# A change to a kernel

A Trainium2 kernel in raw Bass. Each change is traced through the code before it is run; then its result is given, and at the end why.

## The inputs

From the reference program:

~~~python
D_MODEL = 1024
BATCH = 1
SEQ = 256
DEPTH = 1
HEAD_DIM = 64
DIFF_WIDTH = D_MODEL // 2
DIFF_V_DIM = 2 * HEAD_DIM
N_DIFF_HEADS = DIFF_WIDTH // DIFF_V_DIM
MOBA_WIDTH = D_MODEL - DIFF_WIDTH
N_MOBA_HEADS = MOBA_WIDTH // HEAD_DIM
MIX_WIDTH = DIFF_WIDTH + MOBA_WIDTH
DQ_COLS = N_DIFF_HEADS * 2 * HEAD_DIM
DK_COLS = N_DIFF_HEADS * 2 * HEAD_DIM
DV_COLS = N_DIFF_HEADS * DIFF_V_DIM
MQ_COLS = N_MOBA_HEADS * HEAD_DIM
MK_COLS = N_MOBA_HEADS * HEAD_DIM
MV_COLS = N_MOBA_HEADS * HEAD_DIM
IN_WIDTH = DQ_COLS + DK_COLS + DV_COLS + MQ_COLS + MK_COLS + MV_COLS
Q_BLOCK = 128
MOBA_Q_BLOCK = 64
MOBA_BLOCK = 256
MOBA_TOPK = 3
N_BUCKETS = 32
MAX_DISTANCE = 128
N_BIAS_HEADS = N_DIFF_HEADS + N_MOBA_HEADS
N_GROUPS = 4
EXPERTS_PER_GROUP = 8
N_EXPERTS = N_GROUPS * EXPERTS_PER_GROUP
EXPERT_TOPK = 2
EXPERT_FF = D_MODEL // 2
EPS = 1e-6
NEG = -1e30
kernel_name = "hymba_diff_moba_hmoe_block"
_drawn_inputs = setup_inputs
def setup_inputs(seed: int = 0) -> dict:
    key = jax.random.key(seed)
    ks = jax.random.split(key, 24)
    f32 = jnp.float32
    nrm = lambda k, shape, s: jax.random.normal(k, shape, f32) * s
    gain = lambda k, shape: 1.0 + 0.05 * jax.random.normal(k, shape, f32)
    d = D_MODEL
    return {
        "x": nrm(ks[0], (BATCH, SEQ, d), 1.0),
        "c": nrm(ks[1], (BATCH, d), 1.0),
        "w_ada": nrm(ks[2], (DEPTH, d, 6 * d), 0.5 * d ** -0.5),
        "b_ada": nrm(ks[3], (DEPTH, 6 * d), 0.01),
        "pre_mix_gain": gain(ks[4], (DEPTH, d)),
        "post_mix_gain": gain(ks[5], (DEPTH, d)),
        "pre_ffn_gain": gain(ks[6], (DEPTH, d)),
        "post_ffn_gain": gain(ks[7], (DEPTH, d)),
        "w_in": nrm(ks[8], (DEPTH, d, IN_WIDTH), d ** -0.5),
        "lambda_q1": nrm(ks[9], (DEPTH, HEAD_DIM), 0.1),
        "lambda_k1": nrm(ks[10], (DEPTH, HEAD_DIM), 0.1),
        "lambda_q2": nrm(ks[11], (DEPTH, HEAD_DIM), 0.1),
        "lambda_k2": nrm(ks[12], (DEPTH, HEAD_DIM), 0.1),
        "diff_head_gain": gain(ks[13], (DEPTH, DIFF_V_DIM)),
        "w_out": nrm(ks[14], (DEPTH, MIX_WIDTH, d), MIX_WIDTH ** -0.5),
        "rel_bias": nrm(ks[15], (N_BUCKETS, N_BIAS_HEADS), 0.5),
        "w_group": nrm(ks[16], (DEPTH, d, N_GROUPS), d ** -0.5),
        "b_group": nrm(ks[17], (DEPTH, N_GROUPS), 0.01),
        "w_expert": nrm(ks[18], (DEPTH, d, N_EXPERTS), d ** -0.5),
        "b_expert": nrm(ks[19], (DEPTH, N_EXPERTS), 0.01),
        "w_gate": nrm(ks[20], (DEPTH, N_EXPERTS, d, EXPERT_FF), d ** -0.5),
        "w_up": nrm(ks[21], (DEPTH, N_EXPERTS, d, EXPERT_FF), d ** -0.5),
        "w_down": nrm(ks[22], (DEPTH, N_EXPERTS, EXPERT_FF, d), EXPERT_FF ** -0.5),
    }
def setup_inputs(seed=0):
    import zlib
    import numpy as np
    out = dict(_drawn_inputs(seed))
    spreads = {}
    factors = {'post_ffn_gain': 4.15,
     'lambda_q1': 8.0,
     'lambda_k1': 2.767,
     'b_group': 3.262,
     'b_expert': 2.959}
    for name, (base, spread) in spreads.items():
        noise = np.random.default_rng([zlib.crc32(name.encode()), seed]).standard_normal(out[name].shape)
        drawn = base * np.exp(spread * noise) if base else spread * noise
        out[name] = jnp.asarray(drawn.astype(out[name].dtype))
    for name, factor in factors.items():
        out[name] = (out[name] * factor).astype(out[name].dtype)
    return out
~~~

## The kernel

This version passes the check below. Parts that the changes do not touch are left out, as marked.

~~~python
import math
from contextlib import ExitStack
import concourse.bass as bass
from concourse import mybir
P = 128
SEQ, D = 256, 1024
TT = SEQ // P
DC = D // P
HEAD = 64
N_DIFF, N_MOBA = 4, 8
N_BIAS = N_DIFF + N_MOBA
PAIRS = N_DIFF + N_MOBA // 2
N_BUCKETS, MAX_DISTANCE = 32, 128
N_GROUPS, PER_GROUP = 4, 8
N_EXPERTS = N_GROUPS * PER_GROUP
FF = D // 2
FC = FF // P
EPS, NEG = 1e-6, -1e30
LAMBDA_INIT = 0.8 - 0.6 * math.exp(-0.3 * 0)
UW = 2048
RING = 12
AHEAD = 2
UPE = 6
SPLITS = 4
SLOTS = 64
PASSES = SEQ // SLOTS
def prologue_units():
    units = [("ada", 0, k) for k in range(DC)]
    ada2 = [("ada", a, k) for a in (1, 2) for k in range(DC)]
    for b in range(6):
        units += [("win", b, 0), ("win", b, 1)]
        n = 3 if b < 4 else 2
        units += ada2[:n]
        ada2 = ada2[n:]
    return units + [("wout", u, 0) for u in range(4)]
UNITS = prologue_units()
BASE = len(UNITS)
UNIT_AT = {u: n for n, u in enumerate(UNITS)}
def on_tensor(unit):
    return unit[0] == "ada" and unit[1] == 0 and unit[2] % 2 == 1
ADA_ORDER = [u for u in UNITS if u[0] == "ada" and not on_tensor(u)]
FIRST_ADA = DC // 2
def slot_of(n):
    return n % RING
def uses_of(n):
    return n // RING + 1
def buckets():
    exact = N_BUCKETS // 2
    def bucket(d):
        if d < exact:
            return d
        return min(exact + int(math.log(d / exact) / math.log(MAX_DISTANCE / exact) * (N_BUCKETS - exact)),
                   N_BUCKETS - 1)
# ... lines 54 to 60 left out
def build(nc, x, c, w_ada, b_ada, pre_mix_gain, post_mix_gain, pre_ffn_gain, post_ffn_gain, w_in,
# ... lines 62 to 64 left out
    ALU, ACT, AX = mybir.AluOpType, mybir.ActivationFunctionType, mybir.AxisListType
    ctx = ExitStack()
    with ctx:
        def sb(name, shape, dt=f32, at=ctx):
            return at.enter_context(nc.sbuf_tensor(name, shape, dt))
        def sem(name):
            return ctx.enter_context(nc.semaphore(name))
        W, WL = [], []
        for slot in range(RING):
            with nc.sbuf_tensor(f"W{slot}", [P, UW], f32) as w:
                W.append(w)
            WL.append(sb(f"WL{slot}", [P, UW], f32r))
        X = sb("X", [P, TT, D])
        Hn = sb("Hn", [P, TT, D])
        G2 = sb("G2", [P, D])
# ... lines 80 to 83 left out
        before = sb("before", [P, P])
# ... lines 85 to 88 left out
        st = sb("st", [P, 64])
# ... lines 90 to 93 left out
        LE = N_EXPERTS + 1
        PG = sb("PG", [P, LE, 2, TT])
# ... lines 96 to 103 left out
        S = sb("S", [P, 2, 2, 3 * P], at=early)
        PT = sb("PT", [P, 2, 3 * P], at=early)
# ... lines 106 to 111 left out
        MOD = sb("MOD", [P, 6 * D], at=early)
# ... lines 113 to 115 left out
        sq = MOD[:, 0:D]
        diag = MOD[:, D:2 * D].rearrange("p (n q) -> p n q", n=N_DIFF * TT)
        WH = sb("WH", [P, SPLITS, UW], f32r)
        H3 = sb("H3", [P, 3, TT, D], bf16)
        GU = sb("GU", [P, 2 * FF])
        XT = sb("XT", [P, DC, 2, SLOTS], f32r)
        SG = sb("SG", [P, FC * SLOTS])
        HID = sb("HID", [P, FC, SLOTS])
        HT = sb("HT", [P, FC, 2, SLOTS], f32r)
        YH = sb("YH", [P, D], f32r)
        YL = sb("YL", [P, D], f32r)
        OH = sb("OH", [P, 2, TT, 2 * SLOTS], bf16)
        OG = sb("OG", [P, 2, TT, 2 * SLOTS])
        ST = sb("ST", [P, 2, SEQ], f32r)
        gcol = sb("gcol", [P, 2])
        junk = W[0][:, 0:D]
        PS = ctx.enter_context(nc.psum_tensor("PS", [P, 8, 512], f32))
        OUT = PS[:, 0:4, :].rearrange("p (t n) f -> p t (n f)", t=TT)
        ACC = PS[:, 4:8, :].rearrange("p (t n) f -> p t (n f)", t=TT)
        line_dram = nc.dram_tensor("line_dram", [N_BIAS, 3 * P], f32).ap()
# ... lines 136 to 142 left out
        stat_sq, stat_std, stat_inv = sem("stat_sq"), sem("stat_std"), sem("stat_inv")
        h_ready, hT_mm, hT_ready = sem("h_ready"), sem("hT_mm"), sem("hT_ready")
# ... lines 145 to 149 left out
        out_mm, x2_ready, logit_mm, dve_step = (sem(n) for n in ("out_mm", "x2_ready", "logit_mm", "dve_step"))
# ... lines 151 to 160 left out
        cur_ready, pass_shift, final_row, stored = sem("cur_ready"), sem("pass_shift"), sem("final_row"), sem("stored")
        gained, warm = sem("gained"), sem("warm")
        block = ctx.enter_context(nc.Block())
        def projection_bank(b, half):
            return 2 * (b % 2) + half if b < 3 else half
        def value_bank(g):
            return 6 + g % 2 if g < N_DIFF else 6
        def output_chunk(g):
            return g if g < N_DIFF else 4 + g
        def by_pairs(eng, pair):
            pair(0)
            with eng.Fori(1, N_EXPERTS // 2) as i:
                pair(i)
        def all_passes(eng, one_pass):
            one_pass(0)
            most = eng.value_load(maxcnt[0:1, 0:1], min_val=0, max_val=SEQ)
            for p in range(1, PASSES):
                with eng.If(most > SLOTS * p):
                    one_pass(p)
        def experts_before(i, odd, p):
            return i * 2 + (odd + N_EXPERTS * p)
        def units_before(i, odd, p, u):
            return i * (2 * UPE) + (UPE * odd + u + N_EXPERTS * UPE * p)
        def turn_in_pass(i, odd):
            return odd if isinstance(i, int) else 2
        def ahead(i, odd, u, p):
            return isinstance(i, int) and odd == 0 and u < SPLITS and p == 0
        def ring_slot(odd, u):
            return slot_of(BASE + UPE * odd + u)
        def unit_source(e, u):
            if u < 4:
                w = (w_gate, w_up)[u // 2]
                v = w.rearrange("l e (h k p) f -> h (l e) p k f", p=P, h=2)[u % 2]
            else:
                v = w_down.rearrange("l e (h k p) f -> h (l e) p k f", p=P, h=2)[u - 4]
            return v[bass.ds(e, 1)].rearrange("a p k f -> p (a k) f")
        @block.sync
        def _(sp):
            def load(n, source):
                k = source.shape[1]
                sp.dma_start(W[slot_of(n)][:].rearrange("p (k f) -> p k f", k=k), source).then_inc(unit_in[slot_of(n)], 16)
            def wait_reader(n):
                kind, a, b = UNITS[n]
                if on_tensor(UNITS[n]):
                    sp.wait_ge(ada_mm, b // 2 + 1)
                elif kind == "ada":
                    sp.wait_ge(ada_used, ADA_ORDER.index(UNITS[n]) + 1)
                elif kind == "win":
                    sp.wait_ge(win_used, 2 * (a + 1))
                else:
                    sp.wait_ge(out_mm, TT)
            for n, (kind, a, b) in enumerate(UNITS):
                if n >= RING:
                    wait_reader(n - RING)
                elif n >= AHEAD:
                    sp.wait_ge(unit_in[n - AHEAD], 16)
                if kind == "ada":
                    load(n, w_ada[0, b * P:(b + 1) * P, a * UW:(a + 1) * UW].rearrange("p (k f) -> p k f", k=1))
                elif kind == "win":
                    load(n, w_in[0].rearrange("(h k p) n -> h p k n", h=2, p=P)[b][:, :, a * 512:(a + 1) * 512])
                else:
                    load(n, w_out[0].rearrange("(h k p) n -> h p k n", h=4, p=P)[a])
            def stream(p):
                first = 32 * p * UPE
                for u in range(2 * UPE):
                    if p == 0:
                        wait_reader(BASE + u - RING)
                    else:
                        sp.wait_ge(split_used, first + u + 1 - RING)
                    load(BASE + first + u, unit_source(u // UPE, u % UPE))
                with sp.Fori(1, N_EXPERTS // 2) as i:
                    for u in range(2 * UPE):
                        sp.wait_ge(split_used, i * (2 * UPE) + (first + u + 1 - RING))
                        load(BASE + u, unit_source(i * 2 + u // UPE, u % UPE))
            stream(0)
            sp.wait_ge(placed, 1)
            most = sp.value_load(maxcnt[0:1, 0:1], min_val=0, max_val=SEQ)
            for p in range(1, PASSES):
                with sp.If(most > SLOTS * p):
                    stream(p)
            out_v = out[0].rearrange("(t p) d -> p t d", p=P)
            for part in range(2 * TT):
                t, cols = part // 2, slice(part % 2 * 512, part % 2 * 512 + 512)
                sp.wait_ge(final_row, part + 1)
                sp.dma_start(out_v[:, t, cols], Hn[:, t, cols]).then_inc(stored, 16)
            sp.wait_ge(stored, 16 * 2 * TT)
        @block.gpsimd
        def _(pool):
# ... lines 249 to 259 left out
            nc.gpsimd.iota(num32[:], pattern=[[0, TT], [1, N_EXPERTS]], base=-64, channel_multiplier=0,
                           allow_small_or_imprecise_dtypes=True).then_inc(consts, 1)
            nc.gpsimd.memset(MOD[:, 2 * D:], 0.0).then_inc(rest_zero, 1)
            nc.gpsimd.memset(line[:], NEG).then_inc(pool_step, 1)
            pool.wait_ge(pool_step, 2)
            pool.wait_ge(tab_in, 16)
            spread = buckets()
            for lo, hi, b in spread:
                nc.gpsimd.tensor_scalar(line[:, 255 - hi:256 - lo], ones[0:N_BIAS, 0:1].to_broadcast([N_BIAS, hi - lo + 1]),
                                        tabT[:, b:b + 1], None, ALU.mult).then_inc(table_set, 1)
            pool.wait_ge(table_set, len(spread))
            pool.dma_start(line_dram, line[:]).then_inc(line_out, 16)
# ... lines 272 to 275 left out
            nc.gpsimd.tensor_copy(ident16[:], ident[:]).then_inc(consts, 1)
            nc.gpsimd.tensor_tensor(stack2[:], ident[:, 0:SLOTS], ident[:, SLOTS:P], ALU.add).then_inc(consts, 1)
            pool.wait_ge(inv_rms, 1)
            n = N_DIFF * TT
            nc.gpsimd.tensor_tensor(diag, ident[:].rearrange("p (o q) -> p o q", o=1).to_broadcast([P, n, P]),
                                    st[:, 56:56 + n].rearrange("p (n o) -> p n o", o=1).to_broadcast([P, n, P]),
                                    ALU.mult).then_inc(diag_ready, 1)
            pool.wait_ge(gain_in, 48)
            pool.wait_ge(mod_row, 2)
            nc.gpsimd.tensor_tensor(MOD[:, 2 * D:3 * D], MOD[:, 2 * D:3 * D], gain[:, 1, :], ALU.mult).then_inc(gained, 1)
            pool.wait_ge(mod_row, 4)
            nc.gpsimd.tensor_tensor(MOD[:, 4 * D:5 * D], MOD[:, 4 * D:5 * D], gain[:, 2, :], ALU.mult).then_inc(gained, 1)
            pool.wait_ge(mod_row, 5)
            nc.gpsimd.tensor_tensor(G2[:], G2[:], MOD[:, 5 * D:], ALU.mult).then_inc(gained, 1)
            def column(e, buf):
                nc.gpsimd.tensor_copy(cur[:, buf, :, :], PG[:, bass.ds(e, 1), :, :].rearrange("p e a t -> p (e a) t")).then_inc(cur_ready, 1)
            def prepare(e, buf, m, n):
                pool.wait_ge(cur_ready, m)
                if not isinstance(n, int) or n:
                    pool.wait_ge(onehot_ready, n * (2 * TT))
                column(e + 1, 1 - buf)
                for t in range(TT):
                    nc.gpsimd.tensor_scalar(OH[:, buf, t, :], slot_no[:], cur[:, buf, 0, t:t + 1], None,
                                            ALU.is_equal).then_inc(onehot_ready, 1)
                for t in range(TT):
                    nc.gpsimd.tensor_scalar(OG[:, buf, t, :], slot_no[:], cur[:, buf, 0, t:t + 1],
                                            cur[:, buf, 1, t:t + 1], ALU.is_equal, ALU.mult).then_inc(onehot_ready, 1)
            def one_pass(p):
                at = (N_EXPERTS + 1) * p
# ... lines 305 to 320 left out
        def _(act):
            def broadcast(row, n):
                return bass.AP(row.tensor, row.offset, [[0, P], [1, n]])
            with nc.allow_non_contiguous_dma(reason="small columns"):
                act.dma_start(cT[:], c.rearrange("b (k p) -> p (b k)", p=P)).then_inc(c_in, 16)
                act.dma_start(tabT[:], rel_bias.rearrange("b h -> h b")).then_inc(tab_in, 16)
                act.wait_ge(mod_zero, 1)
                act.dma_start(MOD[0:1, 0:2 * D], b_ada[:, 0:2 * D]).then_inc(ada_b_in, 16)
                act.dma_start(X[:], x[0].rearrange("(t p) d -> p t d", p=P)).then_inc(x_in, 16)
                act.dma_start(gain[:, 0, :], broadcast(pre_mix_gain, D)).then_inc(pre_gain_in, 16)
                act.wait_ge(c_in, 16)
                nc.scalar.activation(cS[:], cT[:], ACT.Silu).then_inc(c_silu, 1)
                act.wait_ge(rest_zero, 1)
                act.dma_start(MOD[0:1, 2 * D:], b_ada[:, 2 * D:]).then_inc(ada_b_rest, 16)
            def root_mean(n, source, squares):
                nc.scalar.activation(squares, source, ACT.Square, accum_out=st[:, n:n + 1]).then_inc(stat_sq, 1)
                act.wait_ge(stat_sq, n + 1)
                nc.scalar.activation(st[:, n:n + 1], st[:, n:n + 1], ACT.Sqrt, bias=epsb[:], scale=1.0 / D).then_inc(stat_std, 1)
            act.wait_ge(x_in, 16)
            act.wait_ge(consts, 1)
            for t in range(TT):
                root_mean(t, X[:, t, :], Hn[:, t, :])
            act.wait_ge(ada_mm, DC // 2)
            nc.scalar.copy(MOD[:, 0:D], PS[:, 0:2, :].rearrange("p b f -> p (b f)")).then_inc(mod_row, 1)
            def bias_matrix(b):
                act.wait_ge(toe_mm, b + 1)
                nc.scalar.copy(toe[:, 2 * b:2 * b + 2, :], PS[:, 4 + b % 4, :].rearrange("p (h j) -> p h j", h=2)).then_inc(toe_ready, 1)
# ... lines 348 to 353 left out
            def projection(half):
                b, h = half // 2, half % 2
                act.wait_ge(win_used, half + 1)
                bank = PS[:, projection_bank(b, h), :]
                if b in (2, 5):
                    nc.scalar.copy(Hn[:, h, (b // 3) * 512:(b // 3) * 512 + 512], bank).then_inc(proj_ready, 1)
                else:
                    chunk = {0: 0, 1: 4, 3: 8, 4: 12}[b] + 2 * h
                    nc.scalar.mul(qkT[:, chunk:chunk + 2, :], bank.rearrange("p (s t) -> p s t", t=SEQ),
                                  HEAD ** -0.5 if b in (0, 3) else 1.0).then_inc(proj_ready, 1)
            def exps(g):
                act.wait_ge(negmax, 2 * (g + 1))
                for m in range(2):
                    for t, cols in ((0, slice(0, P)), (1, slice(P, 3 * P))):
                        col = 16 + 8 * (g % 2) + 2 * t + m
                        nc.scalar.activation(S[:, g % 2, m, cols], S[:, g % 2, m, cols], ACT.Exp,
                                             bias=st[:, col:col + 1],
                                             accum_out=st[:, col + 4:col + 5]).then_inc(exp_ready, 1)
            def transposed(g):
                act.wait_ge(pt_mm, g + 1)
                if g:
                    act.wait_ge(pv_mm, g)
                maps = 1 if g < N_DIFF else 2
                nc.scalar.copy(PT[:, 0:maps, :], PS[:, 4:4 + maps, 0:3 * P]).then_inc(pt_ready, 1)
            def outputs(g):
                act.wait_ge(pv_mm, g + 1)
                y = PS[:, value_bank(g), 0:SEQ]
                nc.scalar.copy(qkT[:, output_chunk(g), :], y).then_inc(y_ready, 1)
                if g < N_DIFF:
                    nc.scalar.activation(sq[:, g * SEQ:(g + 1) * SEQ], y, ACT.Square).then_inc(y_ready, 1)
            with nc.allow_non_contiguous_dma(reason="small columns"):
                for n, row in enumerate((lambda_q1, lambda_q2, lambda_k1, lambda_k2)):
# ... lines 386 to 388 left out
                act.dma_start(gain[:, 2, :], broadcast(pre_ffn_gain, D)).then_inc(gain_in, 16)
                act.dma_start(G2[:], broadcast(post_ffn_gain, D)).then_inc(gain_in, 16)
                act.dma_start(wr[:, :, 0:N_GROUPS], w_group[0].rearrange("(k p) n -> p k n", p=P)).then_inc(router_in, 16)
                act.dma_start(wr[:, :, N_GROUPS:], w_expert[0].rearrange("(k p) n -> p k n", p=P)).then_inc(router_in, 16)
# ... lines 393 to 402 left out
            act.wait_ge(lam_sum, 1)
            nc.scalar.activation(st[:, 10:12], st[:, 8:10], ACT.Exp).then_inc(lam_exp, 1)
            exps(0)
            for j in range(6):
# ... lines 407 to 415 left out
            for g in range(N_DIFF, PAIRS):
                transposed(g)
                if g == 4:
                    exps(5)
                if g + 2 < PAIRS:
                    exps(g + 2)
                if g == 4:
                    act.wait_ge(sq_mm, 1)
                    nc.scalar.activation(st[:, 56:64], PS[:, 7, 0:N_DIFF * TT], ACT.Sqrt, bias=epsb[:],
                                         scale=1.0 / (2 * HEAD)).then_inc(rms_ready, 1)
                part = g - 2
                act.wait_ge(mod_mm, part - 1)
                into = MOD[:, part * D:(part + 1) * D]
                if part == 4:
                    nc.scalar.activation(into, PS[:, 0:2, :].rearrange("p b f -> p (b f)"), ACT.Identity,
                                         bias=ones[:, 0:1]).then_inc(mod_row, 1)
                else:
                    nc.scalar.copy(into, PS[:, 0:2, :].rearrange("p b f -> p (b f)")).then_inc(mod_row, 1)
                outputs(g)
            nc.scalar.activation(st[:, 14:15], epsb[:], ACT.Sqrt).then_inc(warm, 1)
            act.wait_ge(pv_mm, PAIRS)
            act.wait_ge(gained, 3)
            for u in range(SPLITS):
                act.wait_ge(unit_in[ring_slot(0, u)], 16 * uses_of(BASE + u))
                nc.scalar.copy(WH[:, u, :], W[ring_slot(0, u)][:]).then_inc(hi_ready, 1)
            def h2_transposed(t):
                for g in (2 * t, 2 * t + 1):
                    act.wait_ge(hT_mm, 4 + g + 1)
                    nc.scalar.copy(hT[:, 4 * (g % 2):4 * (g % 2) + 4, t * P:(t + 1) * P],
                                   PS[:, 4 + g, :].rearrange("p (k t) -> p k t", k=4)).then_inc(hT_ready, 1)
            for t in range(TT):
                act.wait_ge(out_mm, t + 1)
                root_mean(2 + 2 * t, OUT[:, t, :], Hn[:, t, :])
                if t:
                    h2_transposed(0)
                act.wait_ge(x2_ready, t + 1)
                root_mean(3 + 2 * t, X[:, t, :], Hn[:, t, :])
            h2_transposed(1)
            for part in range(2):
                for t in range(TT):
                    if part:
                        act.wait_ge(rest_ready, t + 1)
                    nc.scalar.copy(H3[:, part, t, :], Hn[:, t, :]).then_inc(part_ready, 1)
            act.wait_ge(group_sub, 1)
            nc.scalar.activation(rt[:, 0, :, 0:N_GROUPS], rt[:, 0, :, 0:N_GROUPS], ACT.Exp).then_inc(group_exp, 1)
            act.wait_ge(pair_sub, 1)
            nc.scalar.activation(st[:, 44:46], st[:, 44:46], ACT.Exp).then_inc(pair_exp, 1)
            act.wait_ge(pos_mm, 1)
            def one_pass(p):
                def split_high(i, odd, u):
                    if ahead(i, odd, u, p):
                        return
                    n = units_before(i, odd, p, u)
                    ready = 16 * uses_of(BASE + UPE * odd + u) + 16 * (N_EXPERTS // 2) * p
                    act.wait_ge(unit_in[ring_slot(odd, u)], i * 16 + ready)
                    if turn_in_pass(i, odd) or u >= SPLITS or p:
                        act.wait_ge(split_used, n + (1 - SPLITS))
                    nc.scalar.copy(WH[:, (UPE * odd + u) % SPLITS, :], W[ring_slot(odd, u)][:]).then_inc(hi_ready, 1)
                def output_high(buf, units):
                    act.wait_ge(split_used, units)
                    nc.scalar.mul(YH[:], PS[:, 2:4, :].rearrange("p b f -> p (b f)"),
                                  gcol[:, buf:buf + 1]).then_inc(yh_ready, 1)
                def tokens(n):
                    act.wait_ge(gather_mm, n + 1)
                    nc.scalar.copy(XT[:, :, 0, :], PS[:, 2, :].rearrange("p (k s) -> p k s", k=DC)).then_inc(xh_ready, 1)
                def gate_up(n):
                    act.wait_ge(split_used, n * UPE + 4)
                    nc.scalar.copy(GU[:], PS[:, 0:2, :].rearrange("p b f -> p (b f)")).then_inc(gu_read, 1)
                def silu(n):
                    act.wait_ge(gt_mm, n + 1)
                    nc.scalar.activation(SG[:], PS[:, 0, 0:FC * SLOTS], ACT.Silu).then_inc(silu_ready, 1)
                def slots(n, buf, used):
                    act.wait_ge(prep_mm, n + 1)
                    if used:
                        act.wait_ge(scat_mm, n - 1)
                    nc.scalar.copy(ST[:, buf, :], PS[:, 1, :].bitcast(bf16)[:, 0:SEQ]).then_inc(scatT_ready, 1)
                    nc.scalar.copy(gcol[:, buf:buf + 1], PS[:, 1, SEQ:SEQ + 1]).then_inc(scatT_ready, 1)
# ... lines 493 to 512 left out
                silu(end - 1)
                nc.scalar.activation(st[:, 14:15], epsb[:], ACT.Sqrt).then_inc(warm, 1)
                output_high(1, UPE * end)
                act.wait_ge(scat_mm, end)
# ... lines 517 to 521 left out
        def _(dve):
            steps = [0]
            def link(ins):
                steps[0] += 1
                ins.then_inc(dve_step, 1)
                dve.wait_ge(dve_step, steps[0])
            def ada(n):
                _, a, k = ADA_ORDER[n]
                at = UNIT_AT[ADA_ORDER[n]]
                dve.wait_ge(unit_in[slot_of(at)], 16 * uses_of(at))
                if n:
                    dve.wait_ge(ada_used, n)
                m = MOD[:, a * UW:(a + 1) * UW]
                nc.vector.scalar_tensor_tensor(m, W[slot_of(at)][:, :], cS[:, k:k + 1], m,
                                               ALU.mult, ALU.add).then_inc(ada_used, 1)
            nc.vector.memset(MOD[:, 0:2 * D], 0.0).then_inc(mod_zero, 1)
            dve.wait_ge(c_silu, 1)
            nc.vector.tensor_copy(cSb, cS[:].rearrange("p (k two) -> p k two", two=2)[:, :, 1:2].to_broadcast([P, DC // 2, P])).then_inc(cs_ready, 1)
# ... lines 540 to 542 left out
            def inverse(n):
                dve.wait_ge(stat_std, n + 1)
                nc.vector.reciprocal(st[:, 48 + n:49 + n], st[:, n:n + 1]).then_inc(stat_inv, 1)
            def modulate(t, scale, shift, n):
                dve.wait_ge(stat_inv, n + 1)
                link(nc.vector.scalar_tensor_tensor(Hn[:, t, :], X[:, t, :], st[:, 48 + n:49 + n], scale, ALU.mult, ALU.mult))
                nc.vector.tensor_tensor(Hn[:, t, :], Hn[:, t, :], shift, ALU.add).then_inc(h_ready, 1)
            inverse(0)
            inverse(1)
# ... lines 552 to 562 left out
            link(nc.vector.tensor_tensor(lams[:, 0:2, :], lams[:, 0:2, :], lams[:, 2:4, :], ALU.mult))
            nc.vector.tensor_reduce(st[:, 8:10], lams[:, 0:2, :], AX.X, ALU.add).then_inc(lam_sum, 1)
            dve.wait_ge(lam_exp, 1)
            link(nc.vector.tensor_tensor(st[:, 12:13], st[:, 11:12], st[:, 10:11], ALU.subtract))
# ... lines 567 to 570 left out
            def scores(g):
# ... lines 572 to 575 left out
                for t, cols, j in ((0, slice(0, P), slice(P, 2 * P)), (1, slice(P, 3 * P), slice(0, 2 * P))):
                    if g < N_DIFF:
                        bias = toe[:, g:g + 1, j].to_broadcast([P, 2, j.stop - j.start])
                    else:
                        h = N_DIFF + 2 * (g - N_DIFF)
                        bias = toe[:, h:h + 2, j]
                    nc.vector.tensor_tensor(S[:, g % 2, :, cols], PS[:, 2:4, cols], bias, ALU.add).then_inc(score_read, 1)
                for t, cols in ((0, slice(0, P)), (1, slice(P, 3 * P))):
                    dve.wait_ge(score_read, 2 * g + 1 + t)
                    nc.vector.tensor_reduce(st[:, s0 + 2 * t:s0 + 2 * t + 2], S[:, g % 2, :, cols], AX.X, ALU.max,
                                            negate=True).then_inc(negmax, 1)
            def probabilities(g):
# ... lines 588 to 591 left out
                if g < N_DIFF:
                    for t in range(2):
                        link(nc.vector.tensor_tensor(st[:, 40 + t:41 + t], st[:, inv + 2 * t + 1:inv + 2 * t + 2], st[:, 13:14], ALU.mult))
                for t, cols in ((0, slice(0, P)), (1, slice(P, 3 * P))):
                    for m in range(2):
                        e = S[:, g % 2, m, cols]
                        r = st[:, inv + 2 * t + m:inv + 2 * t + m + 1]
                        if g < N_DIFF and m == 1:
                            r = st[:, 40 + t:41 + t]
                        ins = nc.vector.tensor_scalar(e, e, r, None, ALU.mult)
                        if g >= N_DIFF:
                            ins.then_inc(prob_ready, 1)
                        elif m == 1:
                            link(ins)
                    if g < N_DIFF:
                        nc.vector.tensor_tensor(S[:, g % 2, 0, cols], S[:, g % 2, 0, cols], S[:, g % 2, 1, cols],
                                                ALU.add).then_inc(prob_ready, 2)
            scores(0)
            ada(FIRST_ADA + 9)
            probabilities(0)
            for g in range(1, 5):
                if g == 1:
                    ada(FIRST_ADA + 10)
                scores(g)
                ada(FIRST_ADA + 10 + g)
                probabilities(g)
            scores(5)
            ada(FIRST_ADA + 15)
            scores(6)
            probabilities(5)
            dve.wait_ge(rms_ready, 1)
            nc.vector.reciprocal(st[:, 56:64], st[:, 56:64]).then_inc(inv_rms, 1)
            def scale_diff(half):
                dve.wait_ge(rms_mm, half + 1)
                yd = qkT[:, 2 * half:2 * half + 2, :].rearrange("p h t -> p (h t)")
                nc.vector.scalar_tensor_tensor(yd, yd, hgain[:], PS[:, 7, :], ALU.mult, ALU.mult).then_inc(ydiff_ready, 1)
            scores(7)
            probabilities(6)
            scale_diff(0)
            probabilities(7)
            scale_diff(1)
            for u in range(SPLITS):
                dve.wait_ge(hi_ready, u + 1)
                nc.vector.tensor_tensor(WL[ring_slot(0, u)][:], W[ring_slot(0, u)][:], WH[:, u, :].bitcast(f32),
                                        ALU.subtract).then_inc(lo_ready, 1)
            dve.wait_ge(gained, 3)
            for t in range(TT):
                n = 2 + 2 * t
                inverse(n)
                dve.wait_ge(stat_inv, n + 1)
                link(nc.vector.scalar_tensor_tensor(Hn[:, t, :], OUT[:, t, :], st[:, 48 + n:49 + n], MOD[:, 2 * D:3 * D],
                                                    ALU.mult, ALU.mult))
                nc.vector.tensor_tensor(X[:, t, :], X[:, t, :], Hn[:, t, :], ALU.add).then_inc(x2_ready, 1)
                inverse(n + 1)
                modulate(t, MOD[:, 4 * D:5 * D], MOD[:, 3 * D:4 * D], n + 1)
            nc.vector.memset(GU[:, 0:256], 0.0).then_inc(zero_ready, 1)
            for t in range(TT):
                dve.wait_ge(hT_mm, 4 + 2 * (t + 1))
                dve.wait_ge(part_ready, t + 1)
                nc.vector.tensor_tensor(Hn[:, t, :], Hn[:, t, :], H3[:, 0, t, :], ALU.subtract).then_inc(rest_ready, 1)
            R = [rt[:, k, :, :] for k in range(10)]
            L = logits[:]
            G, E = L[:, :, 0:N_GROUPS], L[:, :, N_GROUPS:]
            g4 = lambda k: rt[:, k, :, 0:N_GROUPS]
            def spread(v, n):
                return v.rearrange("p (t o) -> p t o", o=1).to_broadcast([P, TT, n])
            def first_of(vals, most, k, n):
                a, b = rt[:, k, :, 0:n], rt[:, k + 1, :, 0:n]
                link(nc.vector.tensor_tensor(a, vals, spread(most, n), ALU.is_equal))
                link(nc.vector.tensor_tensor(b, a, num32[:, :, 0:n], ALU.mult))
                link(nc.vector.tensor_reduce(st[:, 46:48], b, AX.X, ALU.min))
                link(nc.vector.tensor_tensor(a, num32[:, :, 0:n], spread(st[:, 46:48], n), ALU.is_equal))
                return a
            dve.wait_ge(logit_mm, 1)
            link(nc.vector.tensor_copy(L, PS[:, 0, 0:TT * 36].rearrange("p (t n) -> p t n", t=TT)))
            gm, gw, m1, m2, d, t1 = (st[:, a:a + 2] for a in (32, 34, 36, 38, 44, 40))
            link(nc.vector.tensor_reduce(gm, G, AX.X, ALU.max))
            nc.vector.tensor_tensor(g4(0), G, spread(gm, N_GROUPS), ALU.subtract).then_inc(group_sub, 1)
            gsel = first_of(G, gm, 1, N_GROUPS)
            link(nc.vector.tensor_scalar(g4(3), gsel, -1.0, -NEG, ALU.add, ALU.mult))
            link(nc.vector.tensor_tensor(R[4].rearrange("p t (g j) -> p t g j", g=N_GROUPS),
                                         E.rearrange("p t (g j) -> p t g j", g=N_GROUPS),
                                         g4(3).rearrange("p t (g o) -> p t g o", o=1).to_broadcast([P, TT, N_GROUPS, PER_GROUP]),
                                         ALU.add))
            link(nc.vector.tensor_reduce(m1, R[4], AX.X, ALU.max))
            o1 = first_of(R[4], m1, 5, N_EXPERTS)
            link(nc.vector.scalar_tensor_tensor(R[7], o1, 3.0 * NEG, R[4], ALU.mult, ALU.add))
            link(nc.vector.tensor_reduce(m2, R[7], AX.X, ALU.max))
            nc.vector.tensor_tensor(d, m2, m1, ALU.subtract).then_inc(pair_sub, 1)
            o2 = first_of(R[7], m2, 8, N_EXPERTS)
            dve.wait_ge(group_exp, 1)
            nc.vector.tensor_tensor(R[2], o1, o2, ALU.add).then_inc(routed, 1)
            link(nc.vector.tensor_reduce(gw, g4(0), AX.X, ALU.add))
            link(nc.vector.reciprocal(gw, gw))
            dve.wait_ge(pair_exp, 1)
            link(nc.vector.tensor_scalar(t1, d, 1.0, None, ALU.add))
            link(nc.vector.reciprocal(t1, t1))
            link(nc.vector.tensor_tensor(t1, t1, gw, ALU.mult))
            link(nc.vector.tensor_tensor(d, d, t1, ALU.mult))
            link(nc.vector.tensor_tensor(R[6], o1, spread(t1, N_EXPERTS), ALU.mult))
            link(nc.vector.tensor_tensor(R[9], o2, spread(d, N_EXPERTS), ALU.mult))
# ... lines 693 to 701 left out
            for t in range(TT):
                dve.wait_ge(part_ready, TT + t + 1)
                nc.vector.tensor_tensor(H3[:, 2, t, :], Hn[:, t, :], H3[:, 1, t, :], ALU.subtract).then_inc(h3_ready, 1)
            def one_pass(p):
                if p:
                    dve.wait_ge(onehot_ready, 2 * TT * N_EXPERTS * p)
                    nc.vector.tensor_scalar(PG[:, :, 0, :], PG[:, :, 0, :], -float(SLOTS), None, ALU.add).then_inc(pass_shift, 1)
                def split_low(i, odd, u):
                    if ahead(i, odd, u, p):
                        return
                    n = units_before(i, odd, p, u)
                    dve.wait_ge(hi_ready, n + 1)
                    nc.vector.tensor_tensor(WL[ring_slot(odd, u)][:], W[ring_slot(odd, u)][:],
                                            WH[:, (UPE * odd + u) % SPLITS, :].bitcast(f32), ALU.subtract).then_inc(lo_ready, 1)
                def output_low(buf, done):
                    dve.wait_ge(yh_ready, done)
                    nc.vector.scalar_tensor_tensor(YL[:], PS[:, 2:4, :].rearrange("p b f -> p (b f)"), gcol[:, buf:buf + 1],
                                                   YH[:].bitcast(f32), ALU.mult, ALU.subtract).then_inc(yl_ready, 1)
                def tokens_low(n):
                    dve.wait_ge(xh_ready, n + 1)
                    nc.vector.tensor_tensor(XT[:, :, 1, :], PS[:, 2, :].rearrange("p (k s) -> p k s", k=DC),
                                            XT[:, :, 0, :].bitcast(f32), ALU.subtract).then_inc(xt_ready, 1)
                def hidden(n):
                    whole = HID[:].rearrange("p k s -> p (k s)")
                    dve.wait_ge(silu_ready, n + 1)
                    nc.vector.tensor_tensor(HT[:, :, 0, :], SG[:].rearrange("p (k s) -> p k s", k=FC),
                                            PS[:, 0, FC * SLOTS:].rearrange("p (k s) -> p k s", k=FC), ALU.mult).then_inc(hid_step, 1)
                    nc.vector.tensor_tensor(whole, SG[:], PS[:, 0, FC * SLOTS:], ALU.mult).then_inc(hid_step, 1)
                    dve.wait_ge(hid_step, n * 2 + 2)
                    nc.vector.tensor_tensor(HT[:, :, 1, :], HID[:], HT[:, :, 0, :].bitcast(f32), ALU.subtract).then_inc(hid_ready, 1)
                def pair(i):
                    for odd in (0, 1):
                        n = experts_before(i, odd, p)
                        turn = turn_in_pass(i, odd)
                        tokens_low(n)
                        if turn:
                            hidden(n - 1)
                        for u in (0, 1, 2):
                            split_low(i, odd, u)
                        if turn:
                            output_low(1 - odd, n)
                        for u in (3, 4, 5):
                            split_low(i, odd, u)
                by_pairs(dve, pair)
                hidden(N_EXPERTS * (p + 1) - 1)
                output_low(1, N_EXPERTS * (p + 1))
                dve.wait_ge(scat_mm, N_EXPERTS * (p + 1))
            all_passes(dve, one_pass)
            for t in range(TT):
                inverse(6 + t)
                dve.wait_ge(stat_inv, 7 + t)
                for half in range(2):
                    cols = slice(half * 512, half * 512 + 512)
                    link(nc.vector.scalar_tensor_tensor(Hn[:, t, cols], ACC[:, t, cols], st[:, 54 + t:55 + t], G2[:, cols],
                                                        ALU.mult, ALU.mult))
                    nc.vector.tensor_tensor(Hn[:, t, cols], Hn[:, t, cols], X[:, t, cols], ALU.add).then_inc(final_row, 1)
        @block.tensor
        def _(pe):
            def arrived(unit):
                at = UNIT_AT[unit]
                pe.wait_ge(unit_in[slot_of(at)], 16 * uses_of(at))
            pe.wait_ge(consts, 6)
            def sum_rows(parts, first_bank):
                for b, part in enumerate(parts):
                    last = nc.tensor.matmul(PS[:, first_bank + b, :], ones[:], part, start=True, stop=True)
                last.then_inc(mod_mm, 1)
            def mod_parts(a):
                return [MOD[:, a * D + 512 * b:a * D + 512 * b + 512] for b in range(2)]
            pe.wait_ge(cs_ready, 1)
            for i in range(DC // 2):
                if i == DC // 2 - 1:
                    pe.wait_ge(ada_used, FIRST_ADA)
                    for b, part in enumerate(mod_parts(0) + mod_parts(1)):
                        nc.tensor.matmul(PS[:, b, :], ones[:], part, start=False, stop=False)
                arrived(("ada", 0, 2 * i + 1))
                for b in range(4):
                    last = nc.tensor.matmul(PS[:, b, :], cSb[:, i, :], W[slot_of(UNIT_AT["ada", 0, 2 * i + 1])][:, b * 512:(b + 1) * 512],
                                            start=(i == 0), stop=(i == DC // 2 - 1))
                last.then_inc(ada_mm, 1)
            def transpose_h(t, before_h, bank):
                pe.wait_ge(h_ready, before_h + t + 1)
                for half in range(2):
                    for k in range(4):
                        last = nc.tensor.transpose(PS[:, bank + 2 * t + half, k * P:(k + 1) * P],
                                                   Hn[:, t, (4 * half + k) * P:(4 * half + k + 1) * P], ident[:])
                    last.then_inc(hT_mm, 1)
            def flip_bias(b):
                if b == 0:
                    pe.wait_ge(toe_in, 16)
                nc.tensor.matmul(PS[:, 4 + b % 4, :], flip[:], toe[:, 2 * b:2 * b + 2, :].rearrange("p h j -> p (h j)"),
                                 start=True, stop=True).then_inc(toe_mm, 1)
# ... lines 793 to 831 left out
            def transpose_probabilities(g):
                pe.wait_ge(prob_ready, 4 * (g + 1))
                if g:
                    pe.wait_ge(pt_ready, g)
                for m in range(1 if g < N_DIFF else 2):
                    for n in range(3):
                        last = nc.tensor.transpose(PS[:, 4 + m, n * P:(n + 1) * P], S[:, g % 2, m, n * P:(n + 1) * P], ident[:])
                last.then_inc(pt_mm, 1)
# ... lines 840 to 859 left out
            def sum_part(a):
                pe.wait_ge(ada_used, FIRST_ADA + DC * (a // 2))
                if a == 2:
                    pe.wait_ge(proj_ready, 12)
                else:
                    pe.wait_ge(mod_row, a - 1)
                sum_rows(mod_parts(a), 0)
            def spread_inverse(half):
                if half == 0:
                    pe.wait_ge(diag_ready, 1)
                else:
                    pe.wait_ge(ydiff_ready, half)
                nc.tensor.matmul(PS[:, 7, :], ones[:], diag[:, 4 * half:4 * half + 4, :].rearrange("p n q -> p (n q)"),
                                 start=True, stop=True).then_inc(rms_mm, 1)
# ... lines 874 to 912 left out
            def project_out(t, rows, begin, end):
                for k in rows:
                    arrived(("wout", k // 2, 0))
                    for half in range(2):
                        wo = W[slot_of(UNIT_AT["wout", k // 2, 0])][:, (k % 2) * D + half * 512:(k % 2) * D + half * 512 + 512]
                        last = nc.tensor.matmul(PS[:, 2 * t + half, :], qkT[:, output_chunk(k), t * P:(t + 1) * P], wo,
                                                start=(begin and k == rows[0]), stop=(end and k == rows[-1]))
                if end:
                    last.then_inc(out_mm, 1)
            pe.wait_ge(ydiff_ready, 2)
            pe.wait_ge(score_read, 2 * PAIRS)
# ... lines 924 to 944 left out
            E = N_EXPERTS
# ... lines 946 to 953 left out
                def gather(n, buf, turn):
                    pe.wait_ge(onehot_ready, n * (2 * TT) + TT)
                    if turn == 2 or p:
                        pe.wait_ge(yl_ready, n - 1)
                    for k in range(DC):
                        for t in range(TT):
                            for part in range(3):
                                last = nc.tensor.matmul(PS[:, 2, k * SLOTS:(k + 1) * SLOTS], H3[:, part, t, k * P:(k + 1) * P],
                                                        OH[:, buf, t, 0:SLOTS], start=(t == 0 and part == 0),
                                                        stop=(t == TT - 1 and part == 2))
                    last.then_inc(gather_mm, 1)
                def transpose_gate_up(n):
                    pe.wait_ge(gu_read, n + 1)
                    for q in range(2 * FC):
                        last = nc.tensor.matmul(PS[:, 0, q * SLOTS:(q + 1) * SLOTS], GU[:, q * P:(q + 1) * P], stack2[:],
                                                start=True, stop=True)
                    last.then_inc(gt_mm, 1)
                def prepare(n, buf):
                    pe.wait_ge(onehot_ready, (n + 1) * (2 * TT))
                    for t in range(TT):
                        nc.tensor.transpose(PS[:, 1, :].bitcast(bf16)[:, t * P:(t + 1) * P], OH[:, buf, t, :], ident16[:])
                    for t in range(TT):
                        last = nc.tensor.matmul(PS[:, 1, SEQ:SEQ + 1], OG[:, buf, t, :], ones[:, 0:1],
                                                start=(t == 0), stop=(t == TT - 1))
                    last.then_inc(prep_mm, 1)
                def scatter(n, buf):
                    for y, ready in ((YH, yh_ready), (YL, yl_ready)):
                        pe.wait_ge(ready, n + 1)
                        for t in range(TT):
                            for half in range(2):
                                last = nc.tensor.matmul(PS[:, 4 + 2 * t + half, :], ST[:, buf, t * P:(t + 1) * P],
                                                        y[:, half * 512:half * 512 + 512],
                                                        start=False, stop=True, skip_group_check=True)
                    last.then_inc(scat_mm, 1)
                def unit(n, at, outs):
                    for high in (True, False):
                        pe.wait_ge(hi_ready if high else lo_ready, n + 1)
                        w = WH[:, at % SPLITS, :] if high else WL[ring_slot(0, at)][:]
                        for q in range(4):
                            bank, lhsT, begin, end = outs(q, high)
                            last = nc.tensor.matmul(PS[:, bank, :], lhsT, w[:, q * 512:(q + 1) * 512],
                                                    start=begin, stop=end)
                    last.then_inc(split_used, 1)
                def gate_up(n, odd):
                    pe.wait_ge(xt_ready, n + 1)
                    pe.wait_ge(scatT_ready, n * 2 + 2)
                    for u in range(4):
                        def into(q, high):
                            k = 4 * (u % 2) + q
                            return (u // 2, XT[:, k, :, :].rearrange("p a s -> p (a s)"),
                                    k == 0 and high, k == DC - 1 and not high)
                        unit(n * UPE + u, UPE * odd + u, into)
                def down(n, odd):
                    pe.wait_ge(hid_ready, n + 1)
                    for u in (4, 5):
                        def into(q, high):
                            k = 2 * (u - 4) + q // 2
                            return (2 + q % 2, HT[:, k, :, :].rearrange("p a s -> p (a s)"),
                                    k == 0 and high, k == FC - 1 and not high)
                        unit(n * UPE + u, UPE * odd + u, into)
# ... lines 1014 to 1034 left out
_INS = ["x", "c", "w_ada", "b_ada", "pre_mix_gain", "post_mix_gain", "pre_ffn_gain", "post_ffn_gain", "w_in",
        "lambda_q1", "lambda_k1", "lambda_q2", "lambda_k2", "diff_head_gain", "w_out", "rel_bias",
        "w_group", "b_group", "w_expert", "b_expert", "w_gate", "w_up", "w_down"]
_OUT = ((1, 256, 1024), "float32")
def kernel(**inputs):
# ... lines 1040 to 1045 left out
    for name in _INS:
        a = _np.ascontiguousarray(inputs[name])
        arrays[f"in_{name}_dram"] = a
        args.append(nc.dram_tensor(f"in_{name}_dram", a.shape, _mybir.dt.from_np(a.dtype), kind="ExternalInput").ap())
    args.append(nc.dram_tensor("out_0_dram", _OUT[0], _mybir.dt.from_np(_np.dtype(_OUT[1])), kind="ExternalOutput").ap())
# ... lines 1051 to 1054 left out
~~~

## The check

Each version is built for the chip and then run in the instruction-level simulator with its race detector on. The run must end, and the outputs must be finite and agree with the reference within bounds. A version can fail by a data race, a semaphore race, a deadlock, NaN or inf, wrong values, a read of memory that it has not written, or a refusal by the build. The simulator fills memory that was never written with NaN and refuses most reads of bytes that still belong to an earlier tile. The race detector takes semaphore waits and drains, with what follows from them, as order. Queue order serves between TensorE's matmuls and transposes, except in the row-tile case below; on another engine it does not order a compute instruction's write after an earlier compute instruction's read, whatever the distance. It also counts as data races, when nothing orders them, two engines on one PSUM bank and 32-partition quadrant, reads included; two matmuls from different row tiles of one tiling mode into one bank and quadrant; and two Pool instructions in which different Q7 cores both read or both write the same 16 partitions, the cores being counted from each operand's start partition. A wait on an engine's compute instruction covers its earlier compute instructions. Most reads of SBUF or PSUM bytes last written under another tensor's name are refused, padding included.

## Change 1, to the kernel above

~~~diff
--- before.py
+++ after.py
@@ -445,11 +445,11 @@
                                    PS[:, 4 + g, :].rearrange("p (k t) -> p k t", k=4)).then_inc(hT_ready, 1)
             for t in range(TT):
                 act.wait_ge(out_mm, t + 1)
-                root_mean(2 + 2 * t, OUT[:, t, :], Hn[:, t, :])
+                root_mean(2 + 2 * t, OUT[:, t, :], sq)
                 if t:
                     h2_transposed(0)
                 act.wait_ge(x2_ready, t + 1)
-                root_mean(3 + 2 * t, X[:, t, :], Hn[:, t, :])
+                root_mean(3 + 2 * t, X[:, t, :], sq)
             h2_transposed(1)
             for part in range(2):
                 for t in range(TT):
@@ -637,13 +637,18 @@
             dve.wait_ge(gained, 3)
             for t in range(TT):
                 n = 2 + 2 * t
+                dve.wait_ge(stat_sq, n + 1)
+                link(nc.vector.tensor_tensor(Hn[:, t, :], OUT[:, t, :], MOD[:, 2 * D:3 * D], ALU.mult))
                 inverse(n)
                 dve.wait_ge(stat_inv, n + 1)
-                link(nc.vector.scalar_tensor_tensor(Hn[:, t, :], OUT[:, t, :], st[:, 48 + n:49 + n], MOD[:, 2 * D:3 * D],
-                                                    ALU.mult, ALU.mult))
-                nc.vector.tensor_tensor(X[:, t, :], X[:, t, :], Hn[:, t, :], ALU.add).then_inc(x2_ready, 1)
+                nc.vector.scalar_tensor_tensor(X[:, t, :], Hn[:, t, :], st[:, 48 + n:49 + n], X[:, t, :],
+                                               ALU.mult, ALU.add).then_inc(x2_ready, 1)
+                dve.wait_ge(x2_ready, t + 1)
+                link(nc.vector.tensor_tensor(Hn[:, t, :], X[:, t, :], MOD[:, 4 * D:5 * D], ALU.mult))
                 inverse(n + 1)
-                modulate(t, MOD[:, 4 * D:5 * D], MOD[:, 3 * D:4 * D], n + 1)
+                dve.wait_ge(stat_inv, n + 2)
+                nc.vector.scalar_tensor_tensor(Hn[:, t, :], Hn[:, t, :], st[:, 49 + n:50 + n], MOD[:, 3 * D:4 * D],
+                                               ALU.mult, ALU.add).then_inc(h_ready, 1)
             nc.vector.memset(GU[:, 0:256], 0.0).then_inc(zero_ready, 1)
             for t in range(TT):
                 dve.wait_ge(hT_mm, 4 + 2 * (t + 1))
@@ -748,13 +753,14 @@
                 dve.wait_ge(scat_mm, N_EXPERTS * (p + 1))
             all_passes(dve, one_pass)
             for t in range(TT):
+                dve.wait_ge(stat_sq, 7 + t)
+                link(nc.vector.tensor_tensor(Hn[:, t, :], ACC[:, t, :], G2[:], ALU.mult))
                 inverse(6 + t)
                 dve.wait_ge(stat_inv, 7 + t)
                 for half in range(2):
                     cols = slice(half * 512, half * 512 + 512)
-                    link(nc.vector.scalar_tensor_tensor(Hn[:, t, cols], ACC[:, t, cols], st[:, 54 + t:55 + t], G2[:, cols],
-                                                        ALU.mult, ALU.mult))
-                    nc.vector.tensor_tensor(Hn[:, t, cols], Hn[:, t, cols], X[:, t, cols], ALU.add).then_inc(final_row, 1)
+                    nc.vector.scalar_tensor_tensor(Hn[:, t, cols], Hn[:, t, cols], st[:, 54 + t:55 + t], X[:, t, cols],
+                                                   ALU.mult, ALU.add).then_inc(final_row, 1)
         @block.tensor
         def _(pe):
             def arrived(unit):
~~~

### Trace

1. The diff in order.
 - ScalarE tail: `root_mean(2 + 2 * t, ...)` and `root_mean(3 + 2 * t, ...)` put their squares in `sq` (`MOD[:, 0:D]`), no longer in `Hn[:, t, :]`.
 - VectorE residual loop: a new wait on `stat_sq` at n+1; OUT times gain into Hn (linked); a fused scale-and-add into X; a wait on `x2_ready`; X times `MOD[:, 4 * D:5 * D]` into Hn (linked); a fused scale-and-shift into Hn, incrementing `h_ready`.
 - VectorE end: a new wait on `stat_sq` at 7+t; a full-row ACC times G2 into Hn (linked); two fused half rows incrementing `final_row`.

2. Does the `sq` write collide with a reader of `MOD[:, 0:D]`? The last printed use of `sq` is `outputs(g)` for g < 4, consumed under `sq_mm`. ScalarE itself runs `act.wait_ge(sq_mm, 1)` at g == 4, before the tail. The shift and scale in `MOD[:, 0:2 * D]` served the first modulation, and ScalarE already overwrote that range with the `outputs` squares. `sum_part` and the residual loop use 2D and above; diag starts at D. No later reader of `sq` is printed.

3. Do successive `sq` writes order? The ScalarE sequence is n = 2, 3, 4, 5. Each Square increments `stat_sq`, then `act.wait_ge(stat_sq, n + 1)` waits for 3, 4, 5, 6 before the next step. Every write of `sq` has therefore completed before the following one.

4. Does `sq` share bytes with a later tensor? `MOD` is taken from `early`, and `WH`, `H3`, `GU` and others come after it; the lines that close `early` and list its other members are left out. WH is 4 × 2048 × 4 = 32,768 bytes and is filled by ScalarE before the new squares, so an overlap there would be damaging. MOD columns 2D to 5D are live after that fill, so WH cannot reach them. The printed `act.wait_ge(pv_mm, PAIRS)` and `act.wait_ge(gained, 3)` before the fill fit S, PT and gain being what it covers: WH covering `MOD[:, 5 * D:]` from a lower base would also cover the live 2D to 5D. Whether WH ends below MOD column 0 cannot be formed from the printed lines, so this remains a small unknown.
 H3 is safe in any layout: ScalarE copies into it only after `h2_transposed(1)`, and the squares were waited for through `stat_sq`. The GU memset follows VectorE's wait on `stat_std` 6, which follows the n = 5 Square. `sq` is never read afterwards, so bytes under the wrong name are not read through it.

5. VectorE, t = 0, n = 2. `dve.wait_ge(stat_sq, 3)` is met only by ScalarE's third Square, because ScalarE increments in sequence 1, 2, 3. That Square has read `OUT[:, 0, :]` in banks 0 and 1, so the new VectorE read of those banks cannot coincide with it. TensorE may be producing t = 1 in banks 2 and 3, which are different banks. `out_mm` 1 is inherited through the Square.

6. Who still reads Hn when VectorE first writes it? Hn held the values that feed the `pv_mm` matmuls. ScalarE waits `pv_mm` at PAIRS before this tail, and VectorE's `stat_sq` 3 follows that wait. The removed ScalarE writes to Hn also take away their own hazard. MOD 2D:3D is final because of `dve.wait_ge(gained, 3)`.

7. Remaining t = 0 chain. The product is linked, so the fused add reads a landed Hn. `inverse(2)` waits `stat_std` 3 and `stat_inv` 3 guards `st[:, 50:51]`. X is read and written elementwise at the same address in one instruction. `dve.wait_ge(x2_ready, 1)` is met by that instruction alone, so the next Hn write follows its Hn read and the next X read sees the new X. ScalarE's n = 3 Square reads X while VectorE also only reads X. `inverse(3)` waits `stat_std` 4; the new wait `stat_inv` n + 2 = 4 matches, and `st[:, 49 + n:50 + n]` is column 51, the one `inverse(3)` wrote. The in-place Hn update increments `h_ready` once, as `modulate` did.

8. t = 1, n = 4. The wait is `stat_sq` 5, from ScalarE's fifth Square. Could a cycle arise with `h2_transposed(0)`, which ScalarE runs before its n = 5 Square? It needs `hT_mm` 5 and 6, hence `h_ready` from t = 0, which needs only `stat_std` 4. VectorE meanwhile reads OUT banks 2 and 3, while ScalarE reads banks 4 and 5. `x2_ready` 2 then releases the n = 5 Square, which gives `stat_std` 6 and `stat_inv` 6. No cycle appears.

9. Are the new operands legal? OUT or ACC is the single PSUM input of each tensor_tensor that reads PSUM; the other input is SBUF. The Trainium skill's PSUM page allows VectorE at most one PSUM tensor input. All operands start at partition 0 and are fp32.

10. GU memset after the loop: `link` no longer covers the same instructions, so is a MOD read left open? MOD 2D:3D and 4D:5D readers are linked; 3D:4D is read by the last, unlinked instruction, exactly as the old shift add was. The set of open MOD reads is unchanged.

11. End loop. VectorE has waited `scat_mm` for all passes. ScalarE's final statistics call is in left-out lines; the old `inverse(6 + t)` waits `stat_std` 7+t, and `root_mean` n = 6, 7 makes `stat_sq` 7 and 8. If those squares go to `junk` or to Hn, the wait covers them. At t = 0 VectorE reads banks 4 and 5 while ScalarE may read 6 and 7. Earlier Hn reads by ScalarE and VectorE precede the gathers through `part_ready` and `h3_ready`.

12. Final halves: Hn is linked before both; they touch disjoint columns, so neither needs the other. `final_row` counts 1, 2, 3, 4 and the stores wait on part + 1. No Hn half is rewritten after its increment, since t = 1 uses the other row.

13. Values: (OUT·gain)·inv replaces (OUT·inv)·gain, and the modulation likewise. These differ in fp32 rounding only; a routing flip would need a near tie.

14. Weighing: the riskiest new access is the `sq` store under MOD's allocation. `act.wait_ge(sq_mm, 1)` closes its reader, and the live MOD columns plus the waits before WH argue against overlap. The second riskiest, VectorE's early OUT read, is closed by `dve.wait_ge(stat_sq, n + 1)`. No certain fault was found; a pass is forecast.

Verdict before the run: it passes the check (chance of passing: 86 in 100).

### Result

The version passed the check.

## Why change 1 passed

A near version failed with a data race:

~~~text
PsumBankConflict: PSUM bank conflict (core 0): Activation READ(PS) and the earlier DVE READ(PS) both use PSUM bank 0, partitions 0-31, and nothing orders them: the earlier instruction is DVE instruction #130 and engine Activation is only synchronized with DVE instructions through #125.
Prior Instruction I-2132 : DVE TensorTensor wait:S[out_mm]>=1 out=[dt.float32@Hn_set:[[2048, 128], [1, 1024]]] in=[dt.float32@PS_set:[[4096, 128], [1, 1024]], dt.float32@MOD_set+2048:[[6144, 128], [1, 1024]]] op=AluOpType.mult  update:S[dve_step]++1
[cut]
~~~

From that version to this one:

~~~diff
--- before.py
+++ after.py
@@ -638,5 +638,5 @@
             for t in range(TT):
                 n = 2 + 2 * t
-                dve.wait_ge(out_mm, t + 1)
+                dve.wait_ge(stat_sq, n + 1)
                 link(nc.vector.tensor_tensor(Hn[:, t, :], OUT[:, t, :], MOD[:, 2 * D:3 * D], ALU.mult))
                 inverse(n)
@@ -754,4 +754,5 @@
             all_passes(dve, one_pass)
             for t in range(TT):
+                dve.wait_ge(stat_sq, 7 + t)
                 link(nc.vector.tensor_tensor(Hn[:, t, :], ACC[:, t, :], G2[:], ALU.mult))
                 inverse(6 + t)
~~~

The easiest place to break is the early PSUM read. Before the change, `inverse(n)` stood ahead of VectorE's read of `OUT[:, t, :]`; its `dve.wait_ge(stat_std, n + 1)` is met only after ScalarE's Square of that row and the Sqrt. The change moves the gain product ahead of `inverse(n)`, so it needs its own order against the Square. `dve.wait_ge(stat_sq, n + 1)` gives it: the Square itself increments `stat_sq`, and ScalarE waits for each count before going on.

The near version waited on `out_mm` instead. That semaphore releases ScalarE's Square and VectorE's product together. I-2132 shows it: `S[out_mm]>=1`, reading PS from offset 0 and MOD from 2048, writing Hn, which is t = 0. The Activation read is not named in the printed part; it is likely `root_mean(2, OUT[:, 0, :], ...)`. The message says Activation was synchronized with DVE only through #125, and the product is #130.

The rule is in the check and the message: two engines on one PSUM bank and 32-partition quadrant, reads included. The Trainium skill's PSUM page says the same of read against read. For `sq`, the `sq_mm` wait retires the printed squares first. No run shows the chip.

The trace in hindsight. Step 5 decided it: `stat_sq` 3 is the third Square's own increment, so VectorE cannot read banks 0 and 1 beside it; step 8 gives 5 for t = 1.

Step 2 is false where it says ScalarE "already overwrote that range with the `outputs` squares", the range being `MOD[:, 0:2 * D]`. The squares are 4 × 256 = 1024 columns, `MOD[:, 0:D]`; D to 2D is `diag`, written by Pool. The conclusion about `sq` stands.

Step 4 rested on unprinted layout lines, and step 11 on an unprinted final statistics call. The pass settles in the simulator that neither fails the check, and that the reordered products of step 13 stay within bounds.

To carry over. When a PSUM read is moved ahead of a wait, check which other engine reads the same bank and whether the replacement wait follows that reader, since a wait on the producing matmul alone leaves two readers unordered.
